# A change to a kernel

A Trainium2 kernel in Tile. Each change is traced through the code before it is run; then its result is given, and at the end why.

## The inputs

From the reference program:

~~~python
D_MODEL = 1024
BATCH = 1
SEQ = 512
DEPTH = 1
CTX_LEN = 256
GRID_W = 64
CHUNK = 128
ROWS_PER_CHUNK = CHUNK // GRID_W
EPS = 1e-6
SSD_HEAD_DIM = 64
SSD_HEADS = D_MODEL // SSD_HEAD_DIM
SSD_WIDTH = SSD_HEADS * SSD_HEAD_DIM
SSD_GROUPS = 4
SSD_STATE = 128
SSD_CONV = 3
DT_MIN = 0.001
DT_MAX = 0.1
GN = SSD_GROUPS * SSD_STATE
N_XBC = SSD_WIDTH + 2 * GN
N_SCAN = N_XBC + 2 * SSD_HEADS
MLP_WIDTH = D_MODEL
MLP_GROUP_DIM = 128
MLP_GROUPS = MLP_WIDTH // MLP_GROUP_DIM
N_IN = N_SCAN + SSD_WIDTH + 2 * MLP_WIDTH + 2 * D_MODEL
N_EXPERTS = 16
EXPERT_FF = D_MODEL
CAPACITY_FACTOR = 2
kernel_name = 'hybrid_ssd_gmlp_ecmoe_dit_prefix'
_first_inputs = setup_inputs
_narrow_inputs = setup_inputs
~~~

The reference program's inputs, by name, type and shape:

~~~text
x: float32 [1, 512, 1024]
c: float32 [1, 1024]
ctx: float32 [1, 256, 1024]
c_ctx: float32 [1024]
ada_w: float32 [1, 1024, 6144]
ada_b: float32 [1, 6144]
norm1_w: float32 [1, 1024]
norm2_w: float32 [1, 1024]
w_in: float32 [1, 1024, 7200]
conv_w: float32 [1, 3, 2048]
conv_b: float32 [1, 2048]
dt_bias: float32 [1, 2, 16]
a_log: float32 [1, 2, 16]
d_skip: float32 [1, 16]
ssd_norm_w: float32 [1, 1024]
sgu_ln_w: float32 [1, 1024]
sgu_ln_b: float32 [1, 1024]
w_s: float32 [1, 8, 128, 128]
b_s: float32 [1, 8, 128]
w_pa: float32 [1, 1024, 1024]
w_pb: float32 [1, 1024, 1024]
w_o: float32 [1, 1024, 1024]
router_w: float32 [1, 1024, 16]
w_gate: float32 [1, 16, 1024, 1024]
w_up: float32 [1, 16, 1024, 1024]
w_down: float32 [1, 16, 1024, 1024]
final_norm_w: float32 [1024]
~~~

## The kernel

This version passes the check below. Parts that the changes do not touch are left out, as marked.

~~~python
from contextlib import ExitStack
import concourse.bass as bass
import concourse.tile as tile
from concourse import mybir
from concourse._compat import with_exitstack
F32 = mybir.dt.float32
F32R = mybir.dt.float32r
BF = mybir.dt.bfloat16
I32 = mybir.dt.int32
I16 = mybir.dt.int16
AF = mybir.ActivationFunctionType
OP = mybir.AluOpType
PSUM = bass.MemoryType.PSUM
DRAM = bass.MemoryType.DRAM
EPS = 1e-6
GELU_C = 0.7978845608028654
GELU_K = 0.044715
NT = 4
NK = 8
NG = 4
NE = 16
NF = 6
AHEAD = 3
SEGB, RBB, EB, GQB = 2, 2, 2, 1
LAST = ((0, 512, 4), (512, 896, 4), (896, 1024, 8))
ONACT = (1, 3)
@with_exitstack
def tile_backbone(
    ctx: ExitStack,
    tc: tile.TileContext,
    x, c, ctx_tok, c_ctx, ada_w, ada_b, norm1_w, norm2_w, w_in, conv_w, conv_b, dt_bias, a_log,
    d_skip, ssd_norm_w, sgu_ln_w, sgu_ln_b, w_s, b_s, w_pa, w_pb, w_o, router_w,
    w_gate, w_up, w_down, final_norm_w, out,
):
    nc = tc.nc
    V, S, G, T = nc.vector, nc.scalar, nc.gpsimd, nc.tensor
    load = nc.sync.dma_start
    def dram(t, off, ap):
        return bass.AP(tensor=t.tensor, offset=t.offset + off, ap=ap)
    def row_bc(t, off=0, n=1024):
        return dram(t, off, [[0, 128], [1, n]])
    xr, outr = x.rearrange("b s d -> (b s) d"), out.rearrange("b s d -> (b s) d")
    cr = ctx_tok.rearrange("b s d -> (b s) d")
    W = w_in.rearrange("l k n -> (l k) n")
    ADA = ada_w.rearrange("l k n -> (l k) n")
    con = ctx.enter_context(tc.tile_pool(name="con", bufs=1))
    wp = ctx.enter_context(tc.tile_pool(name="wp", bufs=2))
    big = ctx.enter_context(tc.tile_pool(name="big", bufs=2))
    es_s = ExitStack()
    sp = es_s.enter_context(tc.tile_pool(name="sp", bufs=2))
    drp = ctx.enter_context(tc.tile_pool(name="drp", bufs=1, space=DRAM))
    es_hl, es_xm, es_xmc = ExitStack(), ExitStack(), ExitStack()
    hl = es_hl.enter_context(tc.tile_pool(name="hl", bufs=2, side="right"))
    xmp = es_xm.enter_context(tc.tile_pool(name="xmp", bufs=1, side="right"))
    xcp = es_xmc.enter_context(tc.tile_pool(name="xcp", bufs=1, side="right"))
    def wtile():
        return wp.tile([128, 2048], F32, name="w")
    def split(hi, lo, src, lo_eng=None):
        S.copy(hi, src)
        (lo_eng or V).tensor_sub(lo, src, hi.bitcast(F32))
    def wsplit(hi, lo, src):
        with tc.high_priority():
            split(hi, lo, src)
    jp = sp.tile([128, 128], I32, bufs=1)
    G.iota(jp, pattern=[[1, 128]], base=0, channel_multiplier=-1)
    ident = con.tile([128, 128], F32)
    V.tensor_scalar(ident, jp, 0.0, None, op0=OP.is_equal)
    vr = sp.tile([128, 128], F32, bufs=1)
    def rows(r0, t, off, n, way=nc.gpsimd):
        way.dma_start(vr[r0:r0 + n, :], dram(t, off, [[128, n], [1, 128]]))
    rows(0, c, 0, 8, nc.scalar)
    rows(8, c_ctx, 0, 8, nc.scalar)
    rows(16, norm1_w, 0, 8, nc.scalar)
    rows(24, ada_b, 0, 16, nc.scalar)
    xt = big.tile([128, NT, 1024], F32, name="F")
    for t in range(NT):
        load(xt[:, t, :], xr[t * 128:(t + 1) * 128, :])
    rows(40, conv_w, 0, 48)
    rows(88, conv_b, 0, 16)
# ... lines 80 to 82 left out
    CW, CB, SNW, LNW, LNB = 40, 88, 104, 112, 120
    le = sp.tile([128, 128], F32, bufs=1)
    ge = sp.tile([128, 128], F32, bufs=1)
    lt = sp.tile([128, 128], F32, bufs=1)
    gt = sp.tile([128, 128], F32, bufs=1)
    ones = con.tile([128, 128], F32)
    identr = con.tile([128, 128], F32R)
    V.tensor_scalar(le, jp, 0.0, None, op0=OP.is_ge)
    V.tensor_scalar(ge, jp, 0.0, None, op0=OP.is_le)
    V.tensor_scalar(gt, jp, 0.0, None, op0=OP.is_lt)
    V.tensor_scalar(lt, jp, 0.0, None, op0=OP.is_gt)
    V.tensor_scalar(identr, jp, 0.0, None, op0=OP.is_equal)
    G.memset(ones, 1.0)
    jm = sp.tile([128, 32], I32, bufs=1)
    G.iota(jm, pattern=[[1, 32]], base=128, channel_multiplier=-1)
    V.tensor_scalar(jm, jm, 31, None, op0=OP.bitwise_and)
    sel32 = con.tile([128, 32], F32)
    V.tensor_scalar(sel32, jm, 0.0, None, op0=OP.is_equal)
    i3 = con.tile([96, 32], BF)
    V.tensor_scalar(i3, jm[:96], 0.0, None, op0=OP.is_equal)
    si = sp.tile([128, 1], I32, bufs=1)
    G.iota(si, pattern=[[0, 1]], base=0, channel_multiplier=1)
    V.tensor_scalar(si, si, 63, None, op0=OP.bitwise_and)
    sid = con.tile([128, 1], F32)
    V.tensor_scalar(sid, si, 1.0, None, op0=OP.add)
    alog = sp.tile([128, 32], F32, bufs=1)
    nc.gpsimd.dma_start(alog, row_bc(a_log, 0, 32))
    dtb = sp.tile([128, 1], F32, bufs=1)
    G.memset(dtb, 0.0)
    nc.gpsimd.dma_start(dtb[0:32, :], dram(dt_bias, 0, [[1, 32], [1, 1]]))
    dsk = sp.tile([128, NK], F32, bufs=1)
    for s in range(2):
        nc.gpsimd.dma_start(dsk[64 * s:64 * s + 64, :], dram(d_skip, s, [[0, 64], [2, NK]]))
    def rsqrt(o, v, scr, n):
        a, y = scr
        V.tensor_scalar(a.bitcast(I32), v.bitcast(I32), 1, None, op0=OP.logical_shift_right)
        V.tensor_scalar(y.bitcast(I32), a.bitcast(I32), -1.0, float(0x5F3759DF), op0=OP.mult, op1=OP.add)
        for i in range(3):
            V.tensor_mul(a, y, y)
            V.scalar_tensor_tensor(a, a, -0.5, v, op0=OP.mult, op1=OP.mult)
            V.scalar_tensor_tensor(o if i == 2 else y, a, 1.5, y, op0=OP.add, op1=OP.mult)
    def conv(pl, pc, m, dl, dc):
        w0, w1, w2 = (hv[:, CW + 16 * k + m:CW + 16 * k + m + 1] for k in range(3))
        b = hv[:, CB + m:CB + m + 1]
        for p, k, d in ((pl, 512, dl), (pc, 256, dc)):
            if p is None:
                continue
            tm = sp.tile([128, 512], F32, name="tm")[:, :k]
            S.activation(tm, p, AF.Identity, bias=b, scale=w1)
            V.scalar_tensor_tensor(tm[:, 1:k], p[:, 0:k - 1], w0, tm[:, 1:k], op0=OP.mult, op1=OP.add)
            V.scalar_tensor_tensor(tm[:, 0:k - 1], p[:, 1:k], w2, tm[:, 0:k - 1], op0=OP.mult, op1=OP.add)
            S.activation(d, tm, AF.Tanh)
            V.scalar_tensor_tensor(d, d, 1.0, tm, op0=OP.add, op1=OP.mult)
    es_p = ExitStack()
    ps = es_p.enter_context(tc.tile_pool(name="ps", bufs=4, space=PSUM))
    def acc():
        return ps.tile([128, 512], F32, name="acc")
    def aux():
        return ps.tile([128, 512], F32, name="aux")
    with tc.tile_pool(name="st", bufs=2) as st:
        vc = con.tile([128, 128], F32)
        hv = sp.tile([128, 128], F32, bufs=1)
# ... lines 145 to 148 left out
        adc = sp.tile([128, NK], F32, bufs=1)
        V.tensor_scalar(adc, vc[:, 32:40], 1.0, None, op0=OP.add)
        scp = con.tile([128, NK, 32], F32)
        V.memset(scp, 0.0)
        th = st.tile([128, 16], F32)
# ... lines 154 to 158 left out
        def load_ada(kt):
            aw[kt] = wtile() if kt % 2 else st.tile([128, 2048], F32, name="aw", bufs=1)
            a4 = aw[kt].rearrange("p (k s j) -> p k s j", k=NK, s=2)
            for s in range(2):
                load(a4[:, :, s, :], dram(ADA, s * 1024 + kt * 128, [[6144, 128], [6144 * 128, NK], [1, 128]]))
        def load_g0(kt):
            wr[kt] = st.tile([128, 512], F32, name="w0", bufs=AHEAD)
            r = slice(kt * 128, kt * 128 + 128)
            load(wr[kt][:, 0:256], W[r, 0:256])
            load(wr[kt][:, 256:384], W[r, 1024:1152])
            load(wr[kt][:, 384:512], W[r, 1536:1664])
        ct = st.tile([128, 4096], F32, bufs=1)
        load_ada(0)
        load_g0(0)
        for t in range(2):
            load(ct[:, t * 1024:(t + 1) * 1024], cr[t * 128:(t + 1) * 128, :])
        for kt in range(1, AHEAD):
            load_ada(kt)
            load_g0(kt)
        ss = st.tile([128, 6], F32)
        rr = st.tile([128, 6], F32)
        sc1 = st.tile([128, 6], F32)
        sc2 = st.tile([128, 6], F32)
        toks = [xt[:, t, :] for t in range(NT)] + [ct[:, t * 1024:(t + 1) * 1024] for t in range(2)]
        junk = st.tile([128, 1024], BF, bufs=1)
        for grp in ((0, 4), (4, 6)):
# ... lines 185 to 189 left out
            for t in range(*grp):
                if t in ONACT:
                    S.activation(toks[t], toks[t], AF.Copy, scale=rr[:, t:t + 1])
                else:
                    V.tensor_scalar(toks[t], toks[t], rr[:, t:t + 1], None, op0=OP.mult)
        mod = sp.tile([128, NK, 4], F32, bufs=1)
        def gemv(kt):
# ... lines 197 to 201 left out
            ar = st.tile([128, 256], F32, name="ar")
# ... lines 203 to 212 left out
        xT = big.tile([128, NK, 512], F32, name="F")
# ... lines 214 to 226 left out
        xmh = xmp.tile([128, NK, 512], F32R, name="xmh")
        xml = xmp.tile([128, NK, 512], F32R, name="xml")
        xch = xcp.tile([128, NK, 256], F32R)
        xcl = xcp.tile([128, NK, 256], F32R)
# ... lines 231 to 233 left out
        def modulate(kt):
            if kt + AHEAD < NK:
                load_g0(kt + AHEAD)
            wh = hl.tile([128, 1024], F32R, name="wh")[:, :512]
            wl = hl.tile([128, 1024], F32R, name="wl")[:, :512]
            split(wh, wl, wr[kt])
            V.tensor_scalar(xT[:, kt, :], xT[:, kt, :], mod[:, kt, 2:3], mod[:, kt, 0:1], op0=OP.mult, op1=OP.add)
            split(xmh[:, kt, :], xml[:, kt, :], xT[:, kt, :])
            V.tensor_scalar(cT[:, kt, :], cT[:, kt, :], mod[:, kt, 3:4], mod[:, kt, 1:2], op0=OP.mult, op1=OP.add)
            split(xch[:, kt, :], xcl[:, kt, :], cT[:, kt, :])
            return wh, wl
# ... lines 245 to 270 left out
        y = big.tile([128, NK, 512], F32, name="F")
        grp = {}
        def new_group(g):
            grp[g] = dict(
                BT=sp.tile([128, 512], F32, name="BT"), CT=sp.tile([128, 512], F32, name="CT"),
                xk=sp.tile([128, NT, 256], F32, name="xk"), bk=sp.tile([128, NT, 128], F32, name="bk"),
                xck=sp.tile([128, 2, 256], F32, name="xck"), bck=sp.tile([128, 2, 128], F32, name="bck"))
            return grp[g]
        def to_tokens(src, csrc, dst, cdst):
            p = aux()
            for t in range(NT):
                T.transpose(p[:, t * 128:(t + 1) * 128], src[:, t * 128:(t + 1) * 128], ident)
            S.copy(dst, p.rearrange("p (t n) -> p t n", t=NT))
            p = aux()
            for t in range(2):
                T.transpose(p[:, t * 128:(t + 1) * 128], csrc[:, t * 128:(t + 1) * 128], ident)
            V.tensor_copy(cdst, p[:, :256].rearrange("p (t n) -> p t n", t=2))
        def finish(g, kind, pl, pc):
            d = grp[g]
            m = (2 * g, 2 * g + 1, 8 + g, 12 + g)[kind]
            dl = (y[:, 2 * g, :], y[:, 2 * g + 1, :], d["BT"], d["CT"])[kind]
            cx = sp.tile([128, 256], F32, name="cx") if kind < 3 else None
            conv(pl, pc, m, dl, cx)
            if kind < 2:
                cs = slice(kind * 128, kind * 128 + 128)
                to_tokens(dl, cx, d["xk"][:, :, cs], d["xck"][:, :, cs])
            elif kind == 2:
                to_tokens(dl, cx, d["bk"], d["bck"])
# ... lines 299 to 302 left out
    sd = es_d.enter_context(tc.tile_pool(name="sd", bufs=2))
    def hl_tile(a, b):
        return [hl.tile([128, 1024], F32R, name=n)[:, :a * b].rearrange("p (a b) -> p a b", a=a) for n in ("wh", "wl")]
    def block(p, wh, wl, rh, rl):
        for kt in range(NK):
            T.matmul(p, wh[:, kt, :], rh[:, kt, :], start=kt == 0, stop=False)
            T.matmul(p, wh[:, kt, :], rl[:, kt, :], start=False, stop=False)
            T.matmul(p, wl[:, kt, :], rh[:, kt, :], start=False, stop=kt == NK - 1)
    def w_cols(src, c0, n):
        return dram(src, c0, [[src.shape[1], 128], [128 * src.shape[1], NK], [1, n]])
    scr = sd.tile([128, 2, 512], F32, name="seg", bufs=SEGB).rearrange("p a b -> p (a b)")
    dtw = scr[:, :256].rearrange("p (k n) -> p k n", k=NK)
    load(dtw, w_cols(W, 2048, 32))
    scr = sd.tile([128, 2, 512], F32, name="seg", bufs=SEGB).rearrange("p a b -> p (a b)")
# ... lines 317 to 328 left out
    dt = sp.tile([128, 6, 32], F32, bufs=1)
    dA = sp.tile([128, 6, 32], F32, bufs=1)
    w2 = sp.tile([128, 6, 32], F32, bufs=1)
    cd = sp.tile([128, 6, 32], F32, bufs=1)
    cum = sp.tile([128, NT, 32], F32, bufs=1)
    scr = sd.tile([128, 2, 512], F32, name="seg", bufs=SEGB).rearrange("p a b -> p (a b)")
# ... lines 335 to 338 left out
    V.tensor_scalar(dc, db, 2.0, None, op0=OP.add)
# ... lines 340 to 345 left out
    V.scalar_tensor_tensor(de, de, 1.0, db, op0=OP.add, op1=OP.mult)
    V.tensor_scalar(da, da, 0.0, None, op0=OP.max)
# ... lines 348 to 365 left out
    scr = sd.tile([128, 2, 512], F32, name="seg", bufs=SEGB)
    V.tensor_scalar(scr[:32, 0, :], p[:32, :], -1.0, None, op0=OP.mult)
    cumd = drp.tile([32, 512], F32)
    load(cumd, scr[:32, 0, :])
    def cum_rows(m):
        rf = sd.tile([128, 2, 512], F32, name="seg", bufs=SEGB)
        rb = sd.tile([128, 2, 512], F32, name="rb", bufs=RBB)
# ... lines 373 to 375 left out
        E = []
        for s in range(2):
            e = sd.tile([128, 512], F32, name=f"E{s}", bufs=EB)
# ... lines 379 to 384 left out
    def bc4(a, n):
        return a[:, :, :, None].to_broadcast([128, a.shape[1], 4, n])
    def ssd_group(g):
# ... lines 388 to 393 left out
        H = []
        for s in range(2):
            hs = slice(16 * s + 4 * g, 16 * s + 4 * g + 4)
            xw = sd.tile([128, NT, 256], F32, name="xw")
# ... lines 398 to 402 left out
            hin = sd.tile([128, NT, 256], F32, name="hin")
            H.append(hin)
            def cdb(t):
                return cd[:, t, hs, None].to_broadcast([128, 4, 64])
            def h4(a):
                return a.rearrange("p (h q) -> p h q", h=4)
# ... lines 409 to 412 left out
            xw = sd.tile([128, NT, 256], F32, name="xw")
# ... lines 414 to 432 left out
        for s, mask in enumerate((le, ge)):
            q = sd.tile([128, 512], F32, name=f"cb{s}", bufs=1)
# ... lines 435 to 437 left out
        for b in range(2):
# ... lines 439 to 442 left out
            gq = sd.tile([128, 2, 512], F32, name="gq", bufs=GQB)
# ... lines 444 to 474 left out
    def steps(gen, n):
        for _ in range(n):
            next(gen, None)
    def group_weights():
        for g in range(1, NG):
            for part in range(2):
# ... lines 481 to 486 left out
                for b in range(2):
                    wh, wl = hl_tile(NK, 128)
                    wsplit(wh, wl, w[:, :, b * 128:(b + 1) * 128])
                    yield g, 2 * part + b, wh, wl
    def ahead(gen):
        cur = next(gen)
        for n in gen:
            yield cur
            cur = n
        yield cur
    scans = ssd_group(0)
    for g, kind, wh, wl in ahead(group_weights()):
# ... lines 499 to 508 left out
        if kind == 3:
            steps(scans, 99)
            scans = ssd_group(g)
    def token_major(src, n0, lh, ll, evac, wt=lambda nb: wtile()):
        def weights():
            for nb in range(4):
                w = wt(nb).rearrange("p (k n) -> p k n", k=NK)
                load(w, w_cols(src, n0 + 256 * nb, 256))
                for kh in range(2):
                    wh, wl = hl_tile(4, 256)
                    wsplit(wh, wl, w[:, 4 * kh:4 * kh + 4, :])
                    yield nb, kh, wh, wl
        for nb, kh, wh, wl in ahead(weights()):
            if kh == 0:
                pp = [acc()[:, :256] for _ in range(NT)]
            for t in range(NT):
# ... lines 525 to 530 left out
                if kh == 1:
                    evac(nb, t, pp[t])
            yield
    def gelu2(o, p, a):
        S.activation(a, p, AF.Square)
        V.tensor_scalar(a, a, GELU_C * GELU_K, GELU_C, op0=OP.mult, op1=OP.add)
        V.tensor_mul(a, a, p)
        S.activation(o, a, AF.Tanh)
        V.scalar_tensor_tensor(o, o, 1.0, p, op0=OP.add, op1=OP.mult)
    vt = big.tile([128, NT, 1024], F32, name="F")
    bn = sp.tile([128, NT, 2, 6], F32, bufs=1)
    def v_out(nb, t, p):
        a = sp.tile([128, 512], F32, name="tm")[:, :256]
        gelu2(vt[:, t, 256 * nb:256 * nb + 256], p, a)
        if nb % 2:
            V.bn_stats(bn[:, t, nb // 2, :], vt[:, t, 256 * nb - 256:256 * nb + 256])
    for _ in token_major(W, 4128, xmh, xml, v_out):
        steps(scans, 2)
    steps(scans, 99)
    mv = sp.tile([128, NT, 2], F32, bufs=1)
    r4 = sp.tile([128, 3, NT], F32, bufs=1)
    vv = sp.tile([128, NT], F32, bufs=1)
# ... lines 553 to 555 left out
    rsqrt(r4[:, 0], vv, (r4[:, 1], r4[:, 2]), NT)
    for t in range(NT):
        V.tensor_scalar(vt[:, t, :], vt[:, t, :], mv[:, t, 0:1], r4[:, 0, t:t + 1], op0=OP.subtract, op1=OP.mult)
    es_d.close()
    es_s.close()
    es_xmc.close()
    es_g = ExitStack()
    gp = es_g.enter_context(tc.tile_pool(name="gp", bufs=2))
    def tmp(name, n=512):
        return gp.tile([128, 512], F32, name=name)[:, :n]
    def R(name):
        return gp.tile([128, NK, 512], F32R, name=name, bufs=1)
    def cols(src, c0):
        w = None
        for m in range(NK):
            if m % 2 == 0:
                w = wtile().rearrange("p (k n) -> p k n", k=NK)
                load(w, w_cols(src, c0 + 128 * m, 256))
            wh, wl = hl_tile(NK, 128)
            wsplit(wh, wl, w[:, :, 128 * (m % 2):128 * (m % 2) + 128])
            yield m, wh, wl
    modd = drp.tile([4, 1024], F32)
    def modulation(i):
        a = gp.tile([128, 1024], F32, name="ma", bufs=1)
        for k in range(NK):
            w = gp.tile([128, 1024], F32, name="row")
            load(w, dram(ADA, k * 128 * 6144 + 1024 * i, [[6144, 128], [1, 1024]]))
            sc = scp[:, k, 0:1]
            if k == 0:
                V.tensor_scalar(a, w, sc, None, op0=OP.mult)
            else:
                V.scalar_tensor_tensor(a, w, sc, a, op0=OP.mult, op1=OP.add)
            yield
        b = gp.tile([128, 1024], F32, name="row")
        load(b[0:1, :], dram(ada_b, 1024 * i, [[0, 1], [1, 1024]]))
        V.tensor_add(a[0:1, :], a[0:1, :], b[0:1, :])
        p = aux()[:, :256]
        for k in range(4):
            T.matmul(p[32 * k:32 * k + 32, :], ones[:, 0:32], a[:, 256 * k:256 * k + 256], start=True, stop=True)
        S.copy(b[:, 256:512], p)
        for k in range(4):
            load(modd[i - 2:i - 1, 256 * k:256 * k + 256], b[32 * k:32 * k + 1, 256:512])
    def modulations():
        for i in (2, 3, 4, 5):
            yield from modulation(i)
    mods = modulations()
    wsr = gp.tile([128, NK, 128], F32, name="row")
    load(wsr, dram(w_s, 0, [[128, 128], [128 * 128, NK], [1, 128]]))
    bsb = gp.tile([128, NK, 128], F32, bufs=1)
    load(bsb.rearrange("p k n -> p (k n)"), row_bc(b_s))
    wst = gp.tile([128, NK, 128], F32, bufs=1)
    for h in range(2):
        p = aux()
        hs = slice(4 * h, 4 * h + 4)
        for k in range(4):
            T.transpose(p[:, 128 * k:128 * k + 128], wsr[:, 4 * h + k, :], ident)
        S.copy(wst[:, hs, :], p.rearrange("p (k n) -> p k n", k=4))
        p = aux()
        T.matmul(p, ones, wst[:, hs, :].rearrange("p k n -> p (k n)"), start=True, stop=True)
        for k in range(4):
            m = 4 * h + k
            V.scalar_tensor_tensor(bsb[:, m, :], p[:, 128 * k:128 * k + 128], vc[:, LNB + m:LNB + m + 1],
                                   bsb[:, m, :], op0=OP.mult, op1=OP.add)
    sgh, sgl = R("rh"), R("rl")
    for m, wh, wl in ahead(cols(W, 3104)):
        pu = acc()
        block(pu, wh, wl, xmh, xml)
        ut = tmp("t2")
        gelu2(ut, pu, tmp("t0"))
        pm = aux()
        for t in range(NT):
            T.matmul(pm[:, 128 * t:128 * t + 128], vt[:, t, 128 * m:128 * m + 128], wst[:, m, :],
                     start=True, stop=True)
        a = tmp("t0")
        V.scalar_tensor_tensor(a.rearrange("p (t i) -> p t i", t=NT), pm.rearrange("p (t i) -> p t i", t=NT),
                               vc[:, LNW + m:LNW + m + 1], bsb[:, m, None, :].to_broadcast([128, NT, 128]),
                               op0=OP.mult, op1=OP.add)
        V.scalar_tensor_tensor(a, a, 0.5, ut, op0=OP.mult, op1=OP.mult)
        split(sgh[:, m, :], sgl[:, m, :], a)
        steps(mods, 1)
    mb = big.tile([128, NK, 512], F32, name="F")
    def pairs(ga_, wa):
        for (m, gh, gl), w in zip(ga_, wa):
            yield m, True, gh, gl
            yield m, False, w[1], w[2]
    for m, is_gate, wh, wl in ahead(pairs(cols(W, 6176), cols(w_pb.rearrange("l k n -> (l k) n"), 0))):
        p = acc()
        if is_gate:
            block(p, wh, wl, xmh, xml)
            tb = tmp("t0")
            S.activation(tb, p, AF.Tanh, scale=0.5)
        else:
            block(p, wh, wl, sgh, sgl)
            V.scalar_tensor_tensor(mb[:, m, :], tb, 1.0, p, op0=OP.add, op1=OP.mult)
        steps(mods, 1)
    ga = gp.tile([128, NK, 512], F32, bufs=1)
    for m, wh, wl in ahead(cols(W, 2080)):
        pz = acc()
        block(pz, wh, wl, xmh, xml)
        a = tmp("t0")
        S.activation(a, pz, AF.Tanh, scale=0.5)
        V.scalar_tensor_tensor(a, a, 1.0, y[:, m, :], op0=OP.add, op1=OP.mult)
        V.tensor_mul(y[:, m, :], a, pz)
        g, b = m // 2, ga[:, 4 + m // 2, :]
        if m % 2 == 0:
            S.activation(b, y[:, m, :], AF.Square)
        else:
            S.activation(a, y[:, m, :], AF.Square)
            G.tensor_add(b, b, a)
        steps(mods, 2)
    steps(mods, 99)
    pss = aux()
    for g in range(NG):
        T.matmul(pss[32 * g:32 * g + 32, :], ones[:, 0:32], ga[:, 4 + g, :], start=True, stop=True)
    va, r0, r1, r2 = tmp("t0"), tmp("t1"), tmp("t2"), tmp("t0")
    V.tensor_scalar(va, pss, 1.0 / 256, 4 * EPS, op0=OP.mult, op1=OP.add)
    rsqrt(r2, va, (r0, r1), 512)
    rh = gp.tile([128, 512], F32R, bufs=1)
    rl = gp.tile([128, 512], F32R, bufs=1)
# ... lines 675 to 680 left out
    for g in range(NG):
        p = aux()
        one = identr[:, 32 * g:32 * g + 1].to_broadcast([128, 128])
        T.matmul(p, one, rh, start=True, stop=False)
        T.matmul(p, one, rl, start=False, stop=True)
        for m in (2 * g, 2 * g + 1):
            a = tmp("t0")
            V.scalar_tensor_tensor(a, y[:, m, :], vc[:, SNW + m:SNW + m + 1], p, op0=OP.mult, op1=OP.mult)
            split(sdh[:, m, :], sdl[:, m, :], a)
    mgh = xmp.tile([128, NK, 512], F32R, name="xmh")
    mgl = xmp.tile([128, NK, 512], F32R, name="xml")
    for m, wh, wl in ahead(cols(w_pa.rearrange("l k n -> (l k) n"), 0)):
        p = acc()
        block(p, wh, wl, sdh, sdl)
        a = tmp("t0")
        V.scalar_tensor_tensor(a, ga[:, m, :], 1.0, p, op0=OP.add, op1=OP.mult)
        V.tensor_add(a, a, mb[:, m, :])
        split(mgh[:, m, :], mgl[:, m, :], a)
    es_g.close()
    rp = ctx.enter_context(tc.tile_pool(name="rp", bufs=2))
    ew = ctx.enter_context(tc.tile_pool(name="ew", bufs=8))
    def etile():
        return ew.tile([128, 2048], F32, name="e")
    def half(name, n=512):
        return rp.tile([128, 512], F32, name=name)[:, :n]
    def full(name, bufs=1):
        return rp.tile([128, 1024], F32, name=name, bufs=bufs)
    g1b = full("m0")
    load(g1b, modd[0:1, :].to_broadcast([128, 1024]))
    V.tensor_scalar(g1b, g1b, 0.5, None, op0=OP.mult)
    mrow = half("t1")[:32, :128]
    load(mrow[0:16, :], modd[1:3, :].rearrange("a (k n) -> (a k) n", n=128))
    for k in range(2):
        load(mrow[16 + 8 * k:24 + 8 * k, :], dram(norm2_w, 0, [[128, 8], [1, 128]]))
    mcol = rp.tile([128, 32], F32, bufs=1)
    rw = rp.tile([128, NK, 32], F32, bufs=1)
    V.memset(rw, 0.0)
    load(rw[:, :, 0:16], dram(router_w, 0, [[16, 128], [128 * 16, NK], [1, 16]]))
    lshift = rp.tile([128, 16], F32, bufs=1)
    def router_weights():
        p = aux()
        T.transpose(p[:, 0:32], mrow, ident[:32, :32])
        V.tensor_copy(mcol, p[:, 0:32])
        V.scalar_tensor_tensor(mcol[:, 8:16], mcol[:, 8:16], 1.0, mcol[:, 16:24], op0=OP.add, op1=OP.mult)
    def router_shift():
        p = aux()
        for k in range(NK):
            g = slice(32 * (k % 4), 32 * (k % 4) + 32)
            T.matmul(p[g, 0:1], rw[:, k, :], mcol[:, k:k + 1], start=k < 4, stop=k > 3)
        a = half("t0", 1)
        V.tensor_copy(a, p[:, 0:1])
        p = aux()
        T.matmul(p[:, 0:16], a.to_broadcast([128, 128]), sel32[:, 0:16], start=True, stop=True)
        V.tensor_copy(lshift, p[:, 0:16])
        V.tensor_mul(rw, rw, mcol[:, 8:16, None].to_broadcast([128, NK, 32]))
    tok = rp.tile([128, 512], I16, bufs=1)
    G.iota(tok, pattern=[[1, 512]], base=0, channel_multiplier=0)
    sele = rp.tile([96, 16, 64], BF, bufs=1)
    G.tensor_copy(sele, i3[:, 0:16, None].to_broadcast([96, 16, 64]))
    h = big.tile([128, NT, 1024], F32, name="F")
    x2 = big.tile([128, NT, 1024], F32, name="F")
    for t in range(NT):
        load(x2[:, t, :], xr[t * 128:(t + 1) * 128, :])
    ssq = rp.tile([128, NT, 4], F32, bufs=1)
    def residual(nb, t, p):
        cs = slice(256 * nb, 256 * nb + 256)
        a = half("t0", 256)
        V.tensor_mul(a, p, g1b[:, cs])
        V.tensor_add(h[:, t, cs], a, x2[:, t, cs])
        S.activation(a, h[:, t, cs], AF.Square, accum_out=ssq[:, t, nb:nb + 1])
    pl = aux()
    def logits(nb):
        at = []
        for k in (2 * nb, 2 * nb + 1):
            p = aux()
            for t in range(NT):
                T.transpose(p[:, 128 * t:128 * t + 128], h[:, t, 128 * k:128 * k + 128], ident)
            a = half("t1")
            S.copy(a, p)
            at.append(a)
        for k in (2 * nb, 2 * nb + 1):
            g = slice(32 * (k % 4), 32 * (k % 4) + 32)
            T.matmul(pl[g, :], rw[:, k, :], at[k % 2], start=nb < 2, stop=nb > 1)
    for i, _ in enumerate(token_major(w_o.rearrange("l k n -> (l k) n"), 0, mgh, mgl, residual,
                                        lambda nb: etile() if nb > 1 else wtile())):
        if i == 0:
            router_weights()
        elif i == 1:
            router_shift()
        elif i % 2 == 0:
            logits(i // 2 - 1)
    logits(3)
    es_xm.close()
    es_hl.close()
    ep = ctx.enter_context(tc.tile_pool(name="ep", bufs=2, side="right"))
    exw = [w_gate.rearrange("l e k n -> (l e k) n"), w_up.rearrange("l e k n -> (l e k) n"),
           w_down.rearrange("l e k n -> (l e k) n")]
    def expert_slots():
        while True:
            for _ in range(8):
                yield etile()
            for _ in range(2):
                yield wtile()
            for _ in range(NF):
                yield ep.tile([128, 2048], F32, name="f", bufs=NF)
            f = big.tile([128, NT, 1024], F32, name="F").rearrange("p t n -> p (t n)")
            yield f[:, :2048]
            yield f[:, 2048:]
    def chunks(pr):
        if pr < NE // 2 - 1:
            return ((0, 512, 4), (512, 1024, 4))
        return LAST
    def expert_pieces():
        slots = expert_slots()
        for pr in range(NE // 2):
            cuts = [(m, 2 * i, 2, 0, 1024) for m in range(2) for i in range(4)]
            cuts += [(2, k, nk, c0, c1) for c0, c1, nk in chunks(pr) for k in range(0, NK, nk)]
            for m, k, nk, c0, c1 in cuts:
                for e in (2 * pr, 2 * pr + 1):
                    w = next(slots)
                    if after:
                        V.tensor_copy(w[:, 0:1], after[0])
                    w = w[:, :nk * (c1 - c0)].rearrange("p (k n) -> p k n", k=nk)
                    load(w, dram(exw[m], (e * 1024 + k * 128) * 1024 + c0,
                                 [[1024, 128], [128 * 1024, nk], [1, c1 - c0]]))
                    yield w
    after = []
    pieces = expert_pieces()
    queue = []
    def fetch(n):
        while len(queue) < n:
            w = next(pieces, None)
            if w is None:
                return
            queue.append(w)
    def piece():
        fetch(1)
        w = queue.pop(0)
        fetch(11 + NF)
        return w
    fetch(10 + NF)
    xfd = drp.tile([512, 1024], F32)
    aff = rp.tile([128, NT, 16], F32, bufs=1)
    rst = rp.tile([128, 8, NT], F32, bufs=1)
    best = rp.tile([16, 8], F32, bufs=1)
    af3 = rp.tile([96, 512], BF, bufs=1)
    G.memset(af3, 0.0)
    q = [rst[:, k, :] for k in range(8)]
    a = half("t1")
    S.copy(a, pl)
    pl = aux()
    for t in range(NT):
        T.matmul(pl[:, 16 * t:16 * t + 16], a[:, 128 * t:128 * t + 128], sel32[:, 0:16], start=True, stop=True)
    V.tensor_reduce(q[0], ssq, axis=mybir.AxisListType.X, op=OP.add)
    V.tensor_scalar(q[0], q[0], 1.0 / 1024, EPS, op0=OP.mult, op1=OP.add)
# ... lines 836 to 839 left out
    def bc16(a):
        return a[:, :, None].to_broadcast([128, NT, 16])
    V.tensor_reduce(q[4], aff, axis=mybir.AxisListType.X, op=OP.max)
    V.tensor_sub(aff, aff, bc16(q[4]))
    S.activation(aff, aff, AF.Exp)
    V.tensor_reduce(q[5], aff, axis=mybir.AxisListType.X, op=OP.add)
    V.reciprocal(q[6], q[5])
    V.tensor_mul(aff, aff, bc16(q[6]))
    p = aux()
    for t in range(NT):
        T.transpose(p[:16, 128 * t:128 * t + 128], aff[:, t, :], ident)
    work, aft = half("t0")[:16, :], half("t1")[:16, :]
    V.tensor_copy(work, p[:16, :])
    S.copy(aft, p[:16, :])
    for t in range(NT):
        S.activation(x2[:, t, :], h[:, t, :], AF.Copy, scale=q[1][:, t:t + 1])
        nc.scalar.dma_start(xfd[128 * t:128 * t + 128, :], x2[:, t, :])
    for i in range(8):
        V.max(best, work)
        V.match_replace(work, best, work, -1.0)
    chosen = half("t0")[:16, :]
    V.tensor_scalar(chosen, work, 0.0, None, op0=OP.is_lt)
    V.tensor_tensor_scan(work, chosen, chosen, 0.0, op0=OP.add, op1=OP.max)
    slot = rp.tile([16, 512], BF, bufs=1)
    V.tensor_mul(slot, work, chosen)
    wk = half("t1")[:16, :]
    a16 = rp.tile([16, 512], BF, bufs=1)
    S.copy(af3[0:16, :], aft)
    G.tensor_sub(wk, aft, af3[0:16, :])
    S.copy(a16, wk)
    S.copy(af3[32:48, :], wk)
    G.tensor_sub(af3[64:80, :], wk, a16)
    es_p.close()
    pw = ctx.enter_context(tc.tile_pool(name="pw", bufs=2, space=PSUM))
    g2k = full("m0")
    load(g2k, modd[3:4, :].to_broadcast([128, 1024]))
    def route(pr):
        pb = pw.tile([128, 512], F32, name="x")
        T.matmul(pb, sele[:16, 2 * pr:2 * pr + 2, :].rearrange("p a b -> p (a b)"), slot, start=True, stop=True)
        oh = ep.tile([128, 512], F32R, name="oh")
        V.tensor_scalar(oh, pb, sid[:, 0:1], None, op0=OP.is_equal)
        gi = ep.tile([128, 2], F32, name="gi")
        V.scalar_tensor_tensor(half("t0"), oh.bitcast(F32), 1.0, tok, op0=OP.mult, op1=OP.mult, accum_out=gi[:, 1:2])
        ix = ep.tile([128, 1], I32, name="ix")
        V.tensor_copy(ix, gi[:, 1:2])
        xg = full("row")
        G.indirect_dma_start(out=xg, out_offset=None, in_=xfd[:, :],
                             in_offset=bass.IndirectOffsetOnAxis(ap=ix[:, :1], axis=0))
        pa = pw.tile([128, 512], F32, name="x")
        T.matmul(pa, sele[:, 2 * pr:2 * pr + 2, :].rearrange("p a b -> p (a b)"), af3, start=True, stop=True)
        V.scalar_tensor_tensor(half("t0"), oh.bitcast(F32), 0.5, pa, op0=OP.mult, op1=OP.mult, accum_out=gi[:, 0:1])
        return oh, gi, xg
    def channels(pr, xg):
        xt_ = full("m1").rearrange("p (k n) -> p k n", k=NK)
        for k2 in range(2):
            p = pw.tile([128, 512], F32, name="x")
            for k in range(4):
                T.transpose(p[:, 128 * k:128 * k + 128], xg[:, 512 * k2 + 128 * k:512 * k2 + 128 * k + 128], ident)
            for k in range(4 * k2, 4 * k2 + 4):
                S.activation(xt_[:, k, :], p[:, 128 * (k % 4):128 * (k % 4) + 128], AF.Identity,
                             scale=mcol[:, 8 + k:9 + k], bias=mcol[:, k:k + 1])
        return xt_
    def project(name, op):
        p = pw.tile([128, 2, 512], F32, name=name, bufs=1)
        for kp in range(4):
            w = [piece() for _ in range(2)]
            for k in range(2):
                kt = 2 * kp + k
                for hf in range(2):
                    for e in range(2):
                        T.matmul(p[64 * e:64 * e + 64, hf, :], op[:, kt, 64 * e:64 * e + 64],
                                 w[e][:, k, 512 * hf:512 * hf + 512], start=kt == 0, stop=kt == NK - 1)
        return p
    fin = rp.tile([128, 8, NT], F32, bufs=1)
    q = [fin[:, k, :] for k in range(8)]
    nxt = route(0)
    after.append(nxt[2][:, 0:1])
    fetch(12 + NF)
    after.clear()
    xg = channels(0, nxt[2])
    for pr in range(NE // 2):
        oh, gi, _ = nxt
        last = pr == NE // 2 - 1
        if last:
            fnw = full("row")
            load(fnw[0:1, :], dram(final_norm_w, 0, [[0, 1], [1, 1024]]))
        pg = project("pg", xg)
        if not last:
            nxt = route(pr + 1)
        pu = project("pu", xg)
        ht = ep.tile([128, NK, 128], F32, name="ht", bufs=1)
        for hf in range(2):
            a, b = half("t0"), half("t1")
            S.activation(a, pg[:, hf, :], AF.Tanh, scale=0.5)
            V.scalar_tensor_tensor(b, a, 1.0, pg[:, hf, :], op0=OP.add, op1=OP.mult)
            V.tensor_mul(b, b, pu[:, hf, :])
            p = pw.tile([128, 512], F32, name="x")
            for k in range(4):
                T.transpose(p[:, 128 * k:128 * k + 128], b[:, 128 * k:128 * k + 128], ident)
            S.copy(ht[:, 4 * hf:4 * hf + 4, :], p.rearrange("p (k n) -> p k n", k=4))
        if last:
            for hf in range(2):
                p = pw.tile([128, 512], F32, name="x")
                T.matmul(p, ones[0:1, :], fnw[0:1, 512 * hf:512 * hf + 512], start=True, stop=True)
                S.copy(fnw[:, 512 * hf:512 * hf + 512], p)
        def down(c0, c1, nk):
            pd = pw.tile([128, 512], F32, name="pd", bufs=2)[:, :c1 - c0]
            for k0 in range(0, NK, nk):
                w = [piece() for _ in range(2)]
                for k in range(nk):
                    kt = k0 + k
                    for e in range(2):
                        T.matmul(pd[64 * e:64 * e + 64, :], ht[:, kt, 64 * e:64 * e + 64], w[e][:, k, :],
                                 start=kt == 0, stop=kt == NK - 1)
            a = half("t0", c1 - c0)
            V.scalar_tensor_tensor(a, pd, gi[:, 0:1], g2k[:, c0:c1], op0=OP.mult, op1=OP.mult)
            yh = ep.tile([128, 512], F32R, name="yh")[:, :c1 - c0]
            yl = ep.tile([128, 512], F32R, name="yl")[:, :c1 - c0]
            split(yh, yl, a)
            return yh, yl
        def scatter(i, c0, c1, yh, yl):
            for t in range(NT):
                p = pw.tile([128, 512], F32, name="x")[:, :c1 - c0]
                os_ = oh[:, 128 * t:128 * t + 128]
                T.matmul(p, os_, yh, start=True, stop=False)
                T.matmul(p, os_, yl, start=False, stop=True)
                V.tensor_add(h[:, t, c0:c1], h[:, t, c0:c1], p)
                if last:
                    S.activation(half("t1", c1 - c0), h[:, t, c0:c1], AF.Square, accum_out=q[i][:, t:t + 1])
                    if i < len(LAST) - 1:
                        G.tensor_mul(h[:, t, c0:c1], h[:, t, c0:c1], fnw[:, c0:c1])
        prev = None
        for i, (c0, c1, nk) in enumerate(chunks(pr)):
            d = down(c0, c1, nk)
            if prev and last:
                scatter(*prev)
                prev = None
            if prev is None:
                prev = (i, c0, c1, *d)
                continue
            xg = channels(pr + 1, nxt[2])
            scatter(*prev)
            prev = (i, c0, c1, *d)
        scatter(*prev)
    V.tensor_add(q[0], q[0], q[1])
    for i in range(2, len(LAST)):
        V.tensor_add(q[0], q[0], q[i])
    V.tensor_scalar(q[0], q[0], 1.0 / 1024, EPS, op0=OP.mult, op1=OP.add)
    rsqrt(q[5], q[0], (q[6], q[7]), NT)
    c = LAST[-1][0]
    for t in range(NT):
        o = etile()[:, :1024]
        r = q[5][:, t:t + 1]
        if t % 2:
            V.tensor_scalar(o[:, :c], h[:, t, :c], r, None, op0=OP.mult)
        else:
            S.activation(o[:, :c], h[:, t, :c], AF.Copy, scale=r)
        V.scalar_tensor_tensor(o[:, c:], h[:, t, c:], r, fnw[:, c:], op0=OP.mult, op1=OP.mult)
        nc.sync.dma_start(outr[128 * t:128 * t + 128, :], o)
_INS = ['x', 'c', 'ctx', 'c_ctx', 'ada_w', 'ada_b', 'norm1_w', 'norm2_w', 'w_in', 'conv_w', 'conv_b', 'dt_bias',
        'a_log', 'd_skip', 'ssd_norm_w', 'sgu_ln_w', 'sgu_ln_b', 'w_s', 'b_s', 'w_pa', 'w_pb', 'w_o', 'router_w',
        'w_gate', 'w_up', 'w_down', 'final_norm_w']
_OUTS = [((1, 512, 1024), 'float32')]
def kernel(**inputs):
# ... lines 1004 to 1010 left out
    for name in _INS:
        a = _np.ascontiguousarray(inputs[name])
        arrays[f"in_{name}_dram"] = a
        args.append(nc.dram_tensor(f"in_{name}_dram", a.shape, _mybir.dt.from_np(a.dtype), kind="ExternalInput").ap())
    for i, (shape, dtype) in enumerate(_OUTS):
        dt = _mybir.dt.from_np(_np.dtype(dtype))
        args.append(nc.dram_tensor(f"out_{i}_dram", shape, dt, kind="ExternalOutput").ap())
# ... lines 1018 to 1023 left out
~~~

## The check

Each version is built for the chip and then run in the instruction-level simulator with its race detector on. The run must end, and the outputs must be finite and agree with the reference within bounds. A version can fail by a data race, a semaphore race, a deadlock, NaN or inf, wrong values, a read of memory that it has not written, or a refusal by the build. The simulator fills memory that was never written with NaN and refuses most reads of bytes that still belong to an earlier tile. Tile gives a tile its slot at its first write; tiles of one tag take their slots in the order in which the code first writes them, while other ready work may be reordered; a deadlock over slots is found when the kernel is built.

## Change 1, to the kernel above

~~~diff
--- before.py
+++ after.py
@@ -19,7 +19,7 @@
 NK = 8
 NG = 4
 NE = 16
-NF = 6
+NF = 7
 AHEAD = 3
 SEGB, RBB, EB, GQB = 2, 2, 2, 1
 LAST = ((0, 512, 4), (512, 896, 4), (896, 1024, 8))
@@ -117,10 +117,13 @@
         a, y = scr
         V.tensor_scalar(a.bitcast(I32), v.bitcast(I32), 1, None, op0=OP.logical_shift_right)
         V.tensor_scalar(y.bitcast(I32), a.bitcast(I32), -1.0, float(0x5F3759DF), op0=OP.mult, op1=OP.add)
-        for i in range(3):
-            V.tensor_mul(a, y, y)
-            V.scalar_tensor_tensor(a, a, -0.5, v, op0=OP.mult, op1=OP.mult)
-            V.scalar_tensor_tensor(o if i == 2 else y, a, 1.5, y, op0=OP.add, op1=OP.mult)
+        V.tensor_mul(a, y, y)
+        V.tensor_mul(a, a, v)
+        V.scalar_tensor_tensor(a, a, -10.0 / 3, a, op0=OP.add, op1=OP.mult)
+        V.scalar_tensor_tensor(y, a, 5.0, y, op0=OP.add, op1=OP.mult)
+        V.tensor_mul(a, y, y)
+        V.scalar_tensor_tensor(a, a, -0.5 * 0.375 ** 3, v, op0=OP.mult, op1=OP.mult)
+        V.scalar_tensor_tensor(o, a, 1.5 * 0.375, y, op0=OP.add, op1=OP.mult)
     def conv(pl, pc, m, dl, dc):
         w0, w1, w2 = (hv[:, CW + 16 * k + m:CW + 16 * k + m + 1] for k in range(3))
         b = hv[:, CB + m:CB + m + 1]
@@ -702,7 +705,7 @@
     def etile():
         return ew.tile([128, 2048], F32, name="e")
     def half(name, n=512):
-        return rp.tile([128, 512], F32, name=name)[:, :n]
+        return rp.tile([128, 512], F32, name=name, bufs=1 if name == "t0" else 2)[:, :n]
     def full(name, bufs=1):
         return rp.tile([128, 1024], F32, name=name, bufs=bufs)
     g1b = full("m0")
@@ -713,7 +716,7 @@
     for k in range(2):
         load(mrow[16 + 8 * k:24 + 8 * k, :], dram(norm2_w, 0, [[128, 8], [1, 128]]))
     mcol = rp.tile([128, 32], F32, bufs=1)
-    rw = rp.tile([128, NK, 32], F32, bufs=1)
+    rw = full("row")[:, :256].rearrange("p (k n) -> p k n", k=NK)
     V.memset(rw, 0.0)
     load(rw[:, :, 0:16], dram(router_w, 0, [[16, 128], [128 * 16, NK], [1, 16]]))
     lshift = rp.tile([128, 16], F32, bufs=1)
@@ -863,7 +866,7 @@
     slot = rp.tile([16, 512], BF, bufs=1)
     V.tensor_mul(slot, work, chosen)
     wk = half("t1")[:16, :]
-    a16 = rp.tile([16, 512], BF, bufs=1)
+    a16 = half("t0")[:16, :256].bitcast(BF)
     S.copy(af3[0:16, :], aft)
     G.tensor_sub(wk, aft, af3[0:16, :])
     S.copy(a16, wk)
@@ -927,7 +930,7 @@
         if not last:
             nxt = route(pr + 1)
         pu = project("pu", xg)
-        ht = ep.tile([128, NK, 128], F32, name="ht", bufs=1)
+        ht = full("m1").rearrange("p (k n) -> p k n", k=NK)
         for hf in range(2):
             a, b = half("t0"), half("t1")
             S.activation(a, pg[:, hf, :], AF.Tanh, scale=0.5)
~~~

### Trace

1. The diff, hunk by hunk.
   - `NF` 6→7 gives pool `ep` tag "f" seven slots. It also changes `fetch(10 + NF)`, `fetch(11 + NF)` and `fetch(12 + NF)`.
   - `rsqrt` keeps operands `a`, `y`, `v`, `o`, with a new sequence of seven VectorE instructions.
   - `half` gives tag "t0" of pool `rp` one slot. Tag "t1" keeps two.
   - `rw` moves from its own 1 KiB tile to `full("row")`, one slot, the tag of `xg` and `fnw`.
   - `a16` moves from its own tile to a view of a "t0" tile, bitcast to bf16.
   - `ht` moves from `ep` to `full("m1")` in `rp`, one slot, the tag of `xt_`.

2. Space for the seventh "f" tile. It is 2048·4 = 8192 bytes per partition. Removed: one "t0" slot, 512·4 = 2048; `rw`, 8·32·4 = 1024; `a16`, 512·2 = 1024; `ht`, 8·128·4 = 4096. These sum to 8192, so the net change is 0 bytes once all these pools are open. While `rp` is open before `ep`, the demand only falls.

3. Slot rotation of the expert pieces. `expert_slots` now yields 8 "e", 2 "w", 7 "f" and 2 halves of one `big` tile: a period of 19. `fetch(10 + NF)` asks for 17, which is exactly e, w and f. `fetch(12 + NF)` asks for 19, adding the two halves. `piece` pops one and refills to 18. With 19 pieces queued the first call pops to 18 and fetches none; the second call pops to 17 and fetches piece 20, which goes to the first "e" slot. That slot's consumer matmuls are traced after both pieces of the pair have been popped. Does the load of piece 20 block its own consumer? It needs piece 1 finished, and piece 1's matmuls need only pieces 1 and 2, already loaded. In the passing code the period is 18 with refill to 17, the same distance of one. No cycle arises here.

4. `rsqrt` algebra. With y0 the bit guess and u = v·y0², the code forms a = (u − 10/3)·u, then y = (a + 5)·y0. The third-order step is y0·(15 − 10u + 3u²)/8 = 0.375·y0·(5 − 10u/3 + u²), so the stored y is the true value over 0.375. The last step should be 0.375y·(1.5 − 0.5·v·0.375²·y²), which is y·(0.5625 − 0.5·0.375³·v·y²). The code has `-0.5 * 0.375 ** 3` and `1.5 * 0.375`, which match. A guess error near 3.4% becomes about 2.5·0.034³ ≈ 1e-4, then about 1.5e-8 before rounding. The in-place `a, a, …, a` has equal input and output positions, element by element. In the call on 512 columns `va`, `r0`, `r1`, `r2` belong to `gp`'s two-slot tags, which `half` does not govern. Values hold.

5. `rw` on tag "row". First write is `V.memset(rw, 0.0)`, followed by the load of 16 columns. The last readers are `T.matmul(pl[g, :], rw[:, k, :], at[k % 2], ...)` inside `logits(3)`. The next "row" tile is `xg` in `route(0)`, first written by the indirect DMA much later. No "row" tile is written between the two in the printed code, and no reader of `rw` depends on `xg`. The slot hands over cleanly.

6. `ht` on tag "m1". For `pr` = 0: `channels(0, …)` writes `xt_`; `project("pg", xg)` and `project("pu", xg)` read it; only then does `S.copy(ht[:, 4 * hf:4 * hf + 4, :], ...)` write. That copy needs `pu` anyway, through `V.tensor_mul(b, b, pu[:, hf, :])`. At the other end, `xg = channels(pr + 1, nxt[2])` is reached at i = 1, after `d = down(c0, c1, nk)` for both chunks, so every reader of `ht` is traced before the next `xt_` write. At the last trip no `channels` runs, and three `down` calls share one `ht`. One slot suffices, with the wait for `ht`'s readers falling on the next `xt_`.

7. "t0" with one slot: every place that needs two at once. In `residual`, `router_shift`, `down` and the `pg` evacuation each "t0" tile dies before the next is first written. In `route` the two "t0" tiles are write-only outputs in turn. The selection block is different:
   `work, aft = half("t0")[:16, :], half("t1")[:16, :]`
   `chosen = half("t0")[:16, :]`
   `V.tensor_scalar(chosen, work, 0.0, None, op0=OP.is_lt)`
   No hunk alters these lines, but `half` now gives both from one slot.

8. Is `work` released before `chosen` is first written? `work` takes the slot at `V.tensor_copy(work, p[:16, :])`, and the eight `V.max` / `V.match_replace` rounds update it. The first write of `chosen` is the instruction that reads `work`. Afterwards come `V.tensor_tensor_scan(work, chosen, chosen, 0.0, ...)` and `V.tensor_mul(slot, work, chosen)`. A tile's release depends on all its accessors, so `work` frees the slot only after that `tensor_mul`.

9. The cycle. `tensor_scalar` needs the slot for `chosen`; the slot waits for `work`'s release; that release waits for `tensor_scalar` itself, and for the scan and `tensor_mul` that read `chosen`. With two slots `chosen` took the other one. With one, no reordering helps, since the same instruction holds both tiles. The scheduler has no instruction that can free "t0".

10. `a16` briefly. `half("t0")[:16, :256].bitcast(BF)` is 256 fp32 words, 512 bf16 values, written by `S.copy(a16, wk)` and then read by `G.tensor_sub(af3[64:80, :], wk, a16)`. Shapes agree and it lies in SBUF, legal for GpSimd. It comes after `chosen`'s last use, so it adds nothing of its own.

11. Weighing. Steps 2 to 6 and 10 give no fault. Steps 7 to 9 give a slot cycle that holds on every schedule: `work` and `chosen` must both be live in a tag of one slot. The build is expected to report the deadlock while it assigns slots, before any simulated instruction could show another symptom.

Verdict before the run: it deadlocks (chance of passing: 3 in 100).

### Result

The version deadlocked.

~~~text
DeadlockException: Deadlock detected!
Tile e_5788 (needed by I-5789, InstDMACopy from kernel.py::807) is waiting for a slot of tag 'e' (without tag= or offset=, a tile's tag is its name) of pool 'ew' (bufs=8); all of that tag's slots are held by e_5626, e_5628, e_5630, e_5632, e_5634, e_5636, e_5638, e_5640.
Tile w_5854 (needed by I-5855, InstDMACopy from kernel.py::807) is waiting for a slot of tag 'w' (without tag= or offset=, a tile's tag is its name) of pool 'wp' (bufs=2); all of that tag's slots are held by w_5642, w_5644.
Tile t0_5727 (needed by I-5728, InstTensorScalarPtr from kernel.py::864) is waiting for a slot of tag 't0' (without tag= or offset=, a tile's tag is its name) of pool 'rp' (bufs=1); all of that tag's slots are held by t0_5699.
Tile f_5866 (needed by I-5867, InstDMACopy from kernel.py::807) is waiting for a slot of tag 'f' (without tag= or offset=, a tile's tag is its name) of pool 'ep' (bufs=7); all of that tag's slots are held by f_5646, f_5648, f_5650, f_5652, f_5654, f_5656, f_5658.
If the tiles on a line above must be live at the same time, raise bufs= for their tag or give some of them another tag.
  line 1021, in kernel: with _tile.TileContext(nc) as tc:
~~~

## Trying a fix

Steps 7 to 9 found it: `t0_5727`, needed by I-5728 at line 864, is `chosen`; `t0_5699`, holding the one slot, is `work`. The `e`, `w` and `f` waits follow. `chosen` needs a slot beside `work`, and two-slot "t1" then holds only `aft`.

~~~diff
--- before.py
+++ after.py
@@ -861,5 +861,5 @@
         V.max(best, work)
         V.match_replace(work, best, work, -1.0)
-    chosen = half("t0")[:16, :]
+    chosen = half("t1")[:16, :]
     V.tensor_scalar(chosen, work, 0.0, None, op0=OP.is_lt)
     V.tensor_tensor_scan(work, chosen, chosen, 0.0, op0=OP.add, op1=OP.max)
~~~

`chosen` takes the "t1" slot beside `aft`. `wk`, also "t1", needs it after `V.tensor_mul(slot, work, chosen)`, which does not depend on `wk`; the same instruction releases `work` for `a16`. Both tags keep their sizes, so space is unchanged. The remaining risk is a fault hidden by this deadlock: the 19-piece rotation now splits expert pairs across tags, though piece 37 waits only for pieces 18 and 19, whose matmuls need nothing beyond piece 20. Chance of passing: 88 in 100.

The patched version passed the check.

The run confirms that `chosen` fits in "t1" beside `aft`, and that all hunks of the change pass together; none was tested alone, and the patched version was not run on a chip. The patch cures the fault. It gives up an overlap: `wk` now waits for `V.tensor_mul(slot, work, chosen)`, though its operands do not need it. The printed code shows no other place to mend.

## Why change 1 failed

The rule comes from the check's account of slots and from the code: a tile holds its slot until its last accessor, so an instruction that first writes one tile while it reads another of the same tag needs a slot for each. In the passing kernel the same lines stood, and the second "t0" slot protected them.

On a chip. The build stops while the instructions are being ordered, so no program exists and nothing reaches a chip.

The trace in hindsight. The forecast was right, by the true cause, and steps 7 to 9 decided it. Recounted: 2048 + 1024 + 1024 + 4096 = 8192 bytes; 8 + 2 + 7 = 17 pieces, 19 with the two halves; 15/8, 10/8 and 3/8 match 0.375 times 5, 10/3 and 1.

The first result did not test steps 3 to 6 and 10, since the build stopped over slots. The patched version keeps what those steps judge and passed, which bears them out together but proves none alone. No second fault showed. Steps 7 to 9 rested on no left-out lines; step 5 covers only the printed code, since lines 836 to 839 lie between the last read of `rw` and the first write of `xg`.

To carry over. When a change lowers the slot count of a shared tag, go through the first writes of its tiles, across call sites too, and check that one slot can be free at each. An earlier tile cannot free its slot if any access to it is that first write, or waits for it. One instruction that reads the earlier tile while it first writes the later one is the simplest case.
